# A change to a kernel

A Trainium2 kernel in raw Bass. Each change is traced through the code before it is run; then its result is given, and at the end why.

## The inputs

From the reference program:

~~~python
D_MODEL = 1024
BATCH = 1
SEQ = 1024
DEPTH = 1
DEC_BATCH = 8
DEC_SEQ = 4
PAST_LEN = 256
PAGE_SIZE = 128
MIX_WIDTH = D_MODEL
M_HEADS = 4
M_HEAD_DIM = MIX_WIDTH // 2 // M_HEADS
M_WIDTH = M_HEADS * M_HEAD_DIM
M_CHUNK = 64
A_HEADS = 8
A_HEAD_DIM = (MIX_WIDTH - M_WIDTH) // A_HEADS
A_WIDTH = A_HEADS * A_HEAD_DIM
IDX_HEADS = 8
IDX_DIM = 64
TOPK_MAX = 256
Q_BLOCK = 128
ROPE_THETA = 500000.0
ROT_FRACTION = 4
D_FF = -(-8 * D_MODEL // (3 * 256)) * 256
ALPHA = (2 * DEPTH) ** 0.25
BETA = (8 * DEPTH) ** -0.25
LN_EPS = 1e-5
IN_SPLITS = (M_WIDTH, M_WIDTH, M_WIDTH, M_WIDTH, M_HEADS, M_HEADS,
             A_WIDTH, A_WIDTH, A_WIDTH,
             IDX_HEADS * IDX_DIM, IDX_DIM, IDX_HEADS)
IN_DIM = sum(IN_SPLITS)
kernel_name = "hymba_mlstm_dsa_deepnorm_step"
_drawn_inputs = setup_inputs
def setup_inputs(seed: int = 0) -> dict:
    key = jax.random.key(seed)
    ks = jax.random.split(key, 24)
    n_pages = PAST_LEN // PAGE_SIZE
    n_used = DEC_BATCH * n_pages
    n_pool = n_used + n_used // 4
    nrm = lambda k, shape, scale: jax.random.normal(k, shape, jnp.float32) * scale
    f_bias = jnp.linspace(3.0, 6.0, M_HEADS, dtype=jnp.float32)
    b_gate = jnp.concatenate([nrm(ks[10], (DEPTH, M_HEADS), 0.1),
                              f_bias[None, :] + nrm(ks[11], (DEPTH, M_HEADS), 0.1)], axis=-1)
    return {
        "x_prompt": nrm(ks[0], (BATCH, SEQ, D_MODEL), 1.0),
        "x_sample": nrm(ks[1], (DEC_BATCH, DEC_SEQ, D_MODEL), 1.0),
        "cache_k": nrm(ks[2], (DEPTH, n_pool, PAGE_SIZE, A_HEADS, A_HEAD_DIM), 1.0),
        "cache_v": nrm(ks[3], (DEPTH, n_pool, PAGE_SIZE, A_HEADS, A_HEAD_DIM), 1.0),
        "cache_kidx": nrm(ks[4], (DEPTH, n_pool, PAGE_SIZE, IDX_DIM), 1.0),
        "state_C": nrm(ks[5], (DEPTH, DEC_BATCH, M_HEADS, M_HEAD_DIM, M_HEAD_DIM), 0.1),
        "state_n": nrm(ks[6], (DEPTH, DEC_BATCH, M_HEADS, M_HEAD_DIM), 0.1),
        "state_m": nrm(ks[7], (DEPTH, DEC_BATCH, M_HEADS), 1.0),
        "page_table": jax.random.permutation(ks[8], n_pool)[:n_used].reshape(DEC_BATCH, n_pages).astype(jnp.int32),
        "w_in": nrm(ks[9], (DEPTH, D_MODEL, IN_DIM), D_MODEL ** -0.5),
        "b_gate": b_gate,
        "w_out": nrm(ks[12], (DEPTH, MIX_WIDTH, D_MODEL), MIX_WIDTH ** -0.5 * BETA),
        "ln1_g": 1.0 + nrm(ks[13], (DEPTH, D_MODEL), 0.05),
        "ln1_b": nrm(ks[14], (DEPTH, D_MODEL), 0.02),
        "w_gate": nrm(ks[15], (DEPTH, D_MODEL, D_FF), D_MODEL ** -0.5),
        "w_up": nrm(ks[16], (DEPTH, D_MODEL, D_FF), D_MODEL ** -0.5),
        "w_down": nrm(ks[17], (DEPTH, D_FF, D_MODEL), D_FF ** -0.5 * BETA),
        "ln2_g": 1.0 + nrm(ks[18], (DEPTH, D_MODEL), 0.05),
        "ln2_b": nrm(ks[19], (DEPTH, D_MODEL), 0.02),
    }
def setup_inputs(seed=0):
    import zlib
    import numpy as np
    out = dict(_drawn_inputs(seed))
    spreads = {}
    factors = {'ln1_b': 2.748, 'ln2_b': 2.846}
    for name, (base, spread) in spreads.items():
        noise = np.random.default_rng([zlib.crc32(name.encode()), seed]).standard_normal(out[name].shape)
        drawn = base * np.exp(spread * noise) if base else spread * noise
        out[name] = __import__('jax').numpy.asarray(drawn.astype(out[name].dtype))
    for name, factor in factors.items():
        out[name] = (out[name] * factor).astype(out[name].dtype)
    return out
~~~

## The kernel

This version passes the check below. Parts that the changes do not touch are left out, as marked.

~~~python
import concourse.bass as bass
from concourse import mybir
from contextlib import ExitStack
F32 = mybir.dt.float32
F32R = mybir.dt.float32r
I32 = mybir.dt.int32
ALU = mybir.AluOpType
ACT = mybir.ActivationFunctionType
P = 128
D = 1024
KD = D // P
SEQ = 1024
NB, NT = 8, 4
SMP = NB * NT
T = SEQ + SMP
TILES = SEQ // P + 1
# ... lines 17 to 26 left out
MF = FF // P
# ... lines 28 to 34 left out
RING = 6
# ... lines 36 to 38 left out
def rows(i):
    return SMP if i == LAST else P
def build(nc, x_prompt, x_sample, cache_k, cache_v, cache_kidx, state_C, state_n, state_m, page_table,
# ... lines 42 to 47 left out
    with ctx:
        def sem(name):
            return ctx.enter_context(nc.semaphore(name))
# ... lines 51 to 110 left out
        wsplit = [put(f"w_split{u}", at, 2 * KD * HALF, F32R).rearrange("p (s k n) -> p s k n", s=2, k=KD)
                  for u, at in enumerate((mixT_at, mkT_at))]
        wraw = [put(f"w_unit{u}", at, KD * HALF).rearrange("p (k n) -> p k n", k=KD)
                for u, at in enumerate((kT_at + 2048, iqT_at))]
# ... lines 115 to 128 left out
        PS = [ctx.enter_context(nc.psum_tensor(f"bank{i}", [P, 512], F32)) for i in range(8)]
        square_in = sem("square_in")
        const_in = sem("const_in")
        x_in = [sem(f"x_in{s}") for s in range(3)]
        x_low = sem("x_low")
# ... lines 134 to 137 left out
        wcol_in = sem("wcol_in")
        filled, freed = sem("filled"), sem("freed")
        roped, rope_step = sem("roped"), sem("rope_step")
        stored = [sem(f"stored{s}") for s in range(STG)]
        scored = sem("scored")
        causal_done = sem("causal_done")
        topk_step, topk_turn = sem("topk_step"), sem("topk_turn")
        zeroed = sem("zeroed")
        wsel_done = sem("wsel_done")
        masks_done = sem("masks_done")
        big = ["iq", "ak", "aq", "av", "mv", "mk", "mq", "mo"]
# ... lines 149 to 155 stand in the diff
                out.append(("tm", g, u, i))
# ... lines 157 to 163 stand in the diff
        jobs += [("kxT", q) for q in range(4)] + [("idxd", g) for g in range(2)] + [("scd",)]
        for g in ("ak", "aq", "av", "mv"):
            jobs += tm_jobs(g, 0, g in ("ak", "aq")) + tm_jobs(g, 1, g in ("ak", "aq"))
        jobs += [("gate", w, c) for w in range(2) for c in range(3)]
        for g in ("mk", "mq", "mo"):
            jobs += [("fm", g, m, c) for m in range(4) for c in range(3)]
        pos = {job: n for n, job in enumerate(jobs)}
        fm_no = {job: n for n, job in enumerate(j for j in jobs if j[0] == "fm")}
        unit_end = {}
        for n, j in enumerate(jobs):
            if j[0] == "tm" and j[1] != "ik":
# ... lines 175 to 177 left out
        staged = [j for j in jobs if j[0] == "tm"]
        stage_no = {j: s for s, j in enumerate(staged)}
        rope_jobs = [j for j in staged if j[1] in ("iq", "ik", "ak", "aq")]
        rope_no = {j: r for r, j in enumerate(rope_jobs)}
# ... lines 182 to 186 left out
        idx_jobs = [j for j in jobs if j[0] == "idx"]
        idx_no = {j: r for r, j in enumerate(idx_jobs)}
        turned_into = dict(iq=iqT, ik=kiT, ak=kT, aq=qT)
        def tile_cols(i):
            return slice(i * P, i * P + rows(i))
# ... lines 192 to 212 left out
        for n, (i, h) in enumerate(steps2):
# ... lines 214 to 243 left out
        for n, (i, h) in enumerate(steps2):
            turned_before[n + 1] = turned_before[n] + 1 + (widths[i] > 512)
        def pe_attention(pe):
            pe.wait_ge(freed, len(jobs))
            def scores(n):
                i, h = steps2[n]
                lo = 64 * (h % 2)
                if n >= 2:
                    pe.wait_ge(att_masked, steps_before(n))
                for c in range(-(-widths[i] // 512)):
                    wd = min(512, widths[i] - 512 * c)
                    mm = pe.matmul(scores_bank(n, c)[:, 0:wd], qT[lo:lo + 64, h // 2, tile_cols(i)],
                                   kT[lo:lo + 64, h // 2, 512 * c:512 * c + wd], start=True, stop=True)
# ... lines 257 to 300 left out
        def dve_attention(dve):
# ... lines 302 to 309 left out
            for what, n in schedule:
                if what == "scores":
# ... lines 312 to 317 left out
                    for c in range(nc_):
                        wd = min(512, widths[i] - 512 * c)
                        dve.tensor_tensor_reduce(weights_slot(n)[:, 512 * c:512 * c + wd], scores_bank(n, c)[:, 0:wd],
                                                 mask_of(i)[:, 512 * c:512 * c + wd], 1.0, -3e38, ALU.add, ALU.max,
                                                 m8[:, c:c + 1]).then_inc(neg_step, 1)
                    base = sum(-(-widths[a] // 512) + 1 for a, _ in steps2[:n])
# ... lines 324 to 376 left out
        def sp_attention(sp):
            sp.wait_ge(filled, len(jobs))
            for i in range(TILES):
                r = rows(i)
# ... lines 381 to 385 left out
            for i in range(TILES):
                sp.dma_start(mv_tm[0:rows(i), i, :], mv_dram[i * P:i * P + rows(i), :]).then_inc(mv_loaded, 16)
            for n, dst in enumerate((mkT, mixT[:, 0:4, :], moT)):
# ... lines 389 to 481 left out
        def dve_samples(dve):
            for g in range(2):
# ... lines 484 to 494 left out
                for h in range(AH):
                    lo = 64 * (h % 2)
                    src = PS[6 + g][lo:lo + 64, :].rearrange("p (b q n) -> p b q n", b=4, q=4)
                    c = dve.tensor_copy(qT[lo:lo + 64, h // 2, SEQ + 16 * g:SEQ + 16 * g + 16]
# ... lines 499 to 508 left out
        for word in (kT_at, work0):
            sets.append([put(f"spread_{word}_{r}", word + r * T, T) for r in range(3)])
# ... lines 511 to 574 left out
        def dve_rows(dve):
            dve.wait_ge(freed, pos["gate", 1, 2] + 1)
# ... lines 577 to 586 left out
            dve.tensor_tensor_scan(b_row, not_first, lf, 0.0, ALU.mult, ALU.add)
            dve.tensor_tensor_scan(m_row[:, 0:SEQ], lf[:, 0:SEQ], ig[:, 0:SEQ], 0.0, ALU.add, ALU.max)\
                .then_inc(row_step, 1)
            dve.wait_ge(m_in, 16)
            for b in range(NB):
                c = slice(SEQ + NT * b, SEQ + NT * b + NT)
                dve.tensor_tensor_scan(m_row[:, c], lf[:, c], ig[:, c], m_prev[0:MH, LAST + b:LAST + b + 1],
                                       ALU.add, ALU.max).then_inc(row_step, 1)
            step = 3 + NB
            dve.wait_ge(row_step, step)
# ... lines 597 to 599 left out
            dve.wait_ge(row_step, step + 1)
            dve.tensor_tensor(b_row, b_row, m_row, ALU.subtract).then_inc(row_step, 1)
            dve.wait_ge(row_step, step + 2)
            dve.tensor_tensor(g_row[:, 0:SEQ].rearrange("h (c t) -> h c t", t=P),
                              b_row[:, 0:SEQ].rearrange("h (c t) -> h c t", t=P),
                              m_prev[0:MH, 0:LAST].unsqueeze(2).to_broadcast([MH, LAST, P]), ALU.add)
            dve.tensor_tensor(g_row[:, SEQ:T].rearrange("h (c t) -> h c t", t=NT),
                              b_row[:, SEQ:T].rearrange("h (c t) -> h c t", t=NT),
                              m_prev[0:MH, LAST:LAST + NB].unsqueeze(2).to_broadcast([MH, NB, NT]), ALU.add)\
# ... lines 609 to 619 left out
        def pe_columns(pe):
# ... lines 621 to 626 left out
            for c in range(CK):
                pe.transpose(PS[3][0:rows(c), c * MH:(c + 1) * MH], a_row[:, tile_cols(c)], ident[0:MH, 0:MH])
# ... lines 629 to 631 left out
        def pe_mlstm(pe):
# ... lines 633 to 639 left out
            def scores(h, s):
# ... lines 641 to 644 left out
                for i, c in enumerate(range(4 * s, min(4 * s + 4, CK))):
                    r = rows(c)
# ... lines 647 to 731 left out
        def act_mlstm(act):
# ... lines 733 to 742 left out
            def weights(h):
                wt = sets[h % 2][0]
                act.wait_ge(wt_arg, h + 1)
                for c in range(CK):
                    r = rows(c)
# ... lines 748 to 828 left out
        def dve_mlstm(dve):
            def argument(h):
                wt = sets[h % 2][0]
                dve.wait_ge(bc_freed, 9 * h + 3)
                dve.tensor_tensor(wt[:, 0:SEQ].rearrange("p (c t) -> p c t", t=P),
                                  wt[:, 0:SEQ].rearrange("p (c t) -> p c t", t=P),
                                  causal_t.unsqueeze(1).to_broadcast([P, LAST, P]), ALU.add)
                dve.tensor_tensor(wt[0:SMP, SEQ:T], wt[0:SMP, SEQ:T], new_mask_t, ALU.add).then_inc(wt_arg, 1)
# ... lines 837 to 845 left out
            def carry(h, s):
                gb = sets[h % 2][1]
                for i in range(2):
# ... lines 849 to 851 left out
                    if s < 2:
                        for e in range(2):
# ... lines 854 to 859 left out
                            else:
                                dve.wait_ge(cs_step, LAST * h + c)
                                u = dve.scalar_tensor_tensor(
                                    out=state[:, c, :], in0=state[:, c - 1, :], scalar=gb[:, (c + 1) * P - 1:(c + 1) * P],
                                    in1=bank[:, 2 * e * P:(2 * e + 2) * P], op0=ALU.mult, op1=ALU.add)
# ... lines 865 to 867 left out
                    else:
                        for b in range(4):
                            t = SEQ + NT * (4 * i + b) + NT - 1
                            x = c_smp[:, h % 2, 4 * i + b, :]
                            u = dve.scalar_tensor_tensor(out=x, in0=x, scalar=gb[:, t:t + 1],
                                                         in1=bank[:, b * P:(b + 1) * P], op0=ALU.mult, op1=ALU.add)
                    u.then_inc(cs_done, 1)
            def denominator(h, s):
# ... lines 876 to 885 left out
                if s == 2:
# ... lines 887 to 891 left out
                    dve.tensor_tensor(n_h, n_h, PS[7][:, P:P + NB], ALU.add).then_inc(n_final, 1)
# ... lines 893 to 928 left out
        gain, bias_ = (put(f"norm_{n}", HS0 + 4 * T + r * D, D) for r, n in enumerate(("gain", "bias")))
        wds = ws.rearrange("p (s k n) -> p s k n", s=2, k=2)
        norms = {}
        for name in ("first", "second"):
            norms[name] = {s: sem(f"{name}_{s}") for s in
                           ("gb_in", "stat", "var_in", "std", "shift", "centred", "gained", "normed", "nT", "nput")}
# ... lines 935 to 942 left out
        d_ps, d_added = sem("d_ps"), sem("d_added")
# ... lines 944 to 946 left out
        MD = D // P
        GROUPS = MF // 2
        def sp_out(sp):
# ... lines 950 to 957 left out
            with sp.Fori(1, MD // 2) as j:
                load(j)
        def sp_x_back(sp):
            sp.wait_ge(mix_lo, KD)
            for i in range(TILES):
                src = x_prompt[0, i * P:(i + 1) * P, :] if i < LAST else x_sample.rearrange("b t d -> (b t) d")
                sp.dma_start(x_tm[0:rows(i), i, :], src).then_inc(x_back, 16)
# ... lines 965 to 967 left out
        def pe_out(pe):
            pe.sem_inc(y_ps, 6)
            pe.sem_inc(turned, 6)
# ... lines 971 to 982 left out
            def turn(j, u):
                pe.wait_ge(y_put, j * 6 + (6 + 3 * u + 3))
                for g in range(3):
                    pe.wait_ge(added, j * 6 + (3 * u + g + 1))
                    for i in range(4 * g, min(4 * g + 4, TILES)):
                        mm = pe.transpose(PS[6 + (3 * u + g) % 2][0:rows(i), (i % 4) * P:(i % 4 + 1) * P],
# ... lines 989 to 991 left out
            with pe.Fori(0, MD // 2 - 1) as j:
# ... lines 993 to 996 left out
            product(MD // 2 - 1, 1)
            turn(MD // 2 - 1, 0)
            turn(MD // 2 - 1, 1)
        def act_out(act):
            act.sem_inc(y_put, 6)
# ... lines 1002 to 1017 left out
            with act.Fori(0, MD // 2 - 1) as j:
# ... lines 1019 to 1022 left out
            high(MD // 2 - 1, 1)
            empty(MD // 2 - 1, 0)
            empty(MD // 2 - 1, 1)
        def dve_out(dve):
            dve.sem_inc(added, 2)
            dve.sem_inc(o_lo, 2)
# ... lines 1029 to 1031 left out
            def add(j, u):
                for g in range(3):
# ... lines 1034 to 1041 left out
                    dve.scalar_tensor_tensor(out=x, in0=x, scalar=float(ALPHA), in1=y, op0=ALU.mult, op1=ALU.add)\
                        .then_inc(added, 1)
            def stat(j, u):
                for g in range(3):
                    dve.wait_ge(added, j * 6 + (2 + 3 * u + g + 1))
                    for i in range(4 * g, min(4 * g + 4, TILES)):
                        s = dve.bn_stats(stats[0:rows(i), i, bass.ds(j * 12 + 6 * u, 6)],
                                         x_tm[0:rows(i), i, bass.ds(j * (2 * P) + u * P, P)])
# ... lines 1050 to 1058 left out
            with dve.Fori(0, MD // 2 - 1) as j:
                add(j, 0)
                low(j + 1, 0)
                stat(j, 0)
                add(j, 1)
                low(j + 1, 1)
                stat(j, 1)
            add(MD // 2 - 1, 0)
            stat(MD // 2 - 1, 0)
            add(MD // 2 - 1, 1)
            stat(MD // 2 - 1, 1)
        NEEDS = [-(-(c + 1) * CH // P) for c in range(3)]
        def dve_x1(dve):
# ... lines 1072 to 1074 left out
            dve.wait_ge(col_stat, MD)
            for i in range(TILES):
                r = rows(i)
# ... lines 1078 to 1080 left out
            dve.tensor_scalar(rstd, moments[:, :, 1], float(EPS), None, ALU.add).then_inc(nm["var_in"], 1)
# ... lines 1082 to 1084 left out
            for i in range(TILES + 2):
                if i < TILES:
                    r = rows(i)
# ... lines 1088 to 1090 left out
                if i >= 2:
                    for g in range(2):
# ... lines 1093 to 1095 left out
                        hi, lo = (xs[:, s, 4 * g:4 * g + 4, tile_cols(i - 2)] for s in range(2))
                        dve.tensor_copy(hi, x).then_inc(x1_hi, 1)
                        dve.wait_ge(x1_hi, n + 1)
                        dve.tensor_tensor(lo, x, hi.bitcast(F32), ALU.subtract).then_inc(x1_lo, 1)
# ... lines 1100 to 1102 left out
        def pe_x1(pe, n):
            nm = norms["first"]
            i, g = divmod(n, 2)
            r = rows(i)
# ... lines 1107 to 1113 left out
        def act_x1(act):
            nm = norms["first"]
            act.wait_ge(nm["gb_in"], 32)
            for n in range(2 * TILES):
                i, g = divmod(n, 2)
                act.wait_ge(nm["nT"], n + 1)
                for k in range(4):
                    m = 4 * g + k
                    a = act.activation(y_acc[:, m, tile_cols(i)], PS[6 + n % 2][:, k * P:k * P + rows(i)], ACT.Identity,
                                       bias=bias_col[:, m:m + 1], scale=gain_col[:, m:m + 1])
                a.then_inc(nm["nput"], 1)
        def sp_ffn(sp):
# ... lines 1126 to 1134 left out
            with sp.Fori(0, GROUPS - 1) as g:
# ... lines 1136 to 1139 left out
            gate(GROUPS - 1, 1)
            sp.wait_ge(wd_lo, GROUPS)
            sp.dma_start(wdraw, wd[:, 2 * (GROUPS - 1):2 * GROUPS, :]).then_inc(wd_in, 16)
        def pe_down(pe, g, s, n, d, c):
            pe.wait_ge(d_added, g * (3 * MD) + (n + 1))
            for k in range(2):
                for a, b in PARTS:
                    mm = pe.matmul(PS[6 + n % 2][:, 0:CH], wds[:, a, k, d * P:(d + 1) * P],
                                   hs[:, 2 * s + k, b, c * CH:(c + 1) * CH],
                                   start=(k == 0 and (a, b) == PARTS[0]), stop=(k == 1 and (a, b) == PARTS[-1]))
            mm.then_inc(d_ps, 1)
        def dve_add(dve, g, n, d, c):
            y = y_acc[:, d, c * CH:(c + 1) * CH]
            dve.wait_ge(d_ps, g * (3 * MD) + (3 * MD + n + 1))
            dve.tensor_tensor(y, y, PS[6 + n % 2][:, 0:CH], ALU.add).then_inc(d_added, 1)
        def pe_ffn(pe):
# ... lines 1156 to 1175 left out
            def down(g, s):
                pe.wait_ge(wd_lo, g + 2)
                pe.wait_ge(h_lo2, g * 6 + 6)
                for d in range(MD):
                    for c in range(3):
                        pe_down(pe, g, s, 3 * d + c, d, c)
# ... lines 1182 to 1187 left out
            with pe.Fori(0, (GROUPS - 3) // 2) as j:
                body(j * 2 + 1, 1)
                body(j * 2 + 2, 0)
            body(GROUPS - 2, 1)
            body(GROUPS - 1, 0)
# ... lines 1193 to 1196 left out
        def act_ffn(act):
# ... lines 1198 to 1203 left out
            def high_down(g):
                act.wait_ge(wd_in, g * 16 + 16)
                act.wait_ge(d_ps, g * (3 * MD) + 3 * MD)
# ... lines 1207 to 1214 left out
            with act.Fori(0, GROUPS - 1) as g:
                body(g)
            body(GROUPS - 1, True)
        def dve_ffn(dve):
# ... lines 1219 to 1231 left out
            def add(g):
                for d in range(MD):
                    for c in range(3):
                        dve_add(dve, g, 3 * d + c, d, c)
            def body(g, s):
                hide(g, 0, s)
                add(g - 1)
# ... lines 1239 to 1244 left out
            with dve.Fori(0, (GROUPS - 3) // 2) as j:
                body(j * 2 + 1, 1)
                body(j * 2 + 2, 0)
            body(GROUPS - 2, 1)
            body(GROUPS - 1, 0)
        def pool_ffn(pool):
# ... lines 1251 to 1253 left out
            def low_down(g):
                pool.wait_ge(wd_hi, g + 1)
                pool.tensor_tensor(wds[:, 1], wdraw, wds[:, 0].bitcast(F32), ALU.subtract).then_inc(wd_lo, 1)
            pool.sem_inc(g_lo, 1)
            pool.sem_inc(wd_lo, 1)
            low(0, 0)
            with pool.Fori(0, GROUPS - 1) as g:
                low(g, 1)
                low(g + 1, 0)
                low_down(g)
            low(GROUPS - 1, 1)
# ... lines 1265 to 1277 stand in the diff
                        pe.wait_ge(nm["nput"], n - 3)
                    for k in range(4):
                        mm = pe.transpose(PS[n % 4][0:rows(i), k * P:(k + 1) * P], y_acc[:, 4 * g + k, tile_cols(i)], ident)
# ... lines 1281 to 1287 stand in the diff
        def act_y(act):
            nm = norms["second"]
            def centre(tiles):
                act.wait_ge(nm["shift"], tiles.stop)
                for i in tiles:
                    r = rows(i)
                    act.activation(y_tm[0:r, i, :], y_tm[0:r, i, :], ACT.Identity, bias=moments[0:r, i, 0:1],
                                   scale=rstd[0:r, i:i + 1]).then_inc(nm["centred"], 1)
            for c in range(3):
                for n in range(2 * BATCHES[c].start, 2 * BATCHES[c].stop):
                    i, g = divmod(n, 2)
                    act.wait_ge(nm["nT"], n + 1)
                    act.activation(y_tm[0:rows(i), i, 512 * g:512 * g + 512], PS[n % 4][0:rows(i), :], ACT.Copy)\
# ... lines 1301 to 1305 left out
        def dve_y(dve):
            nm = norms["second"]
            step = 0
            dve.memset(moments, 1.0).then_inc(nm["stat"], 1)
            def stat(c):
                nonlocal step
                for i in BATCHES[c]:
                    r = rows(i)
# ... lines 1314 to 1317 left out
                step += 2 if step == 0 else 1
                dve.wait_ge(nm["stat"], step)
                for i in BATCHES[c]:
                    r = rows(i)
                    s = dve.bn_aggr(moments[0:r, i, :], stats[0:r, i, 0:12])
                s.then_inc(nm["stat"], 1)
                step += 1
                dve.wait_ge(nm["stat"], step)
                t = slice(BATCHES[c].start, BATCHES[c].stop)
                dve.tensor_scalar(rstd[:, t], moments[:, t, 1], float(EPS), None, ALU.add).then_inc(nm["var_in"], 1)
                dve.wait_ge(nm["std"], c + 1)
                dve.reciprocal(rstd[:, t], rstd[:, t]).then_inc(nm["stat"], 1)
                step += 1
                dve.wait_ge(nm["stat"], step)
                for i in BATCHES[c]:
                    dve.scalar_tensor_tensor(out=moments[:, i, 0:1], in0=moments[:, i, 0:1], scalar=-1.0,
                                             in1=rstd[:, i:i + 1], op0=ALU.mult, op1=ALU.mult).then_inc(nm["shift"], 1)
            def scale(c):
                dve.wait_ge(nm["gb_in"], 32)
                for i in BATCHES[c]:
# ... lines 1338 to 1346 stand in the diff
                    scale(c - 1)
            stat(2)
# ... lines 1349 to 1355 stand in the diff
        def sp_phase5(sp):
            sp_out(sp)
            sp_ffn(sp)
            nm = norms["second"]
            sp.wait_ge(d_ps, 3 * MD * GROUPS)
# ... lines 1361 to 1367 stand in the diff
        def pe_phase5(pe):
            pe.wait_ge(gated, MH)
            pe.sem_inc(gu_ps, 6)
            pe.sem_inc(d_ps, 3 * MD)
            pe_out(pe)
            pe_ffn(pe)
            pe_y(pe)
        def act_phase5(act):
            act_out(act)
            high(act, 0, 0)
            act_std(act, norms["first"])
# ... lines 1379 to 1384 left out
        def dve_phase5(dve):
            dve.sem_inc(h_made, 3)
            dve.sem_inc(d_added, 2)
# ... lines 1388 to 1424 left out
        def _(sp):
            sp.dma_start(sq, c_square).then_inc(square_in, 16)
            def load_x(i):
                if i >= 3:
                    sp.wait_ge(filled, pos["xT", i - 3, 1] + 1)
                src = x_prompt[0, i * P:(i + 1) * P, :] if i < LAST else x_sample.rearrange("b t d -> (b t) d")
                sp.dma_start(xin[0:rows(i), i % 3, :], src).then_inc(x_in[i % 3], 16)
            win = w_in[0].rearrange("(k p) n -> p k n", p=P)
            def load_w(n):
                g, u = units[n]
                if n:
                    sp.wait_ge(w_lo, n)
                if n == 4:
                    sp.wait_ge(filled, pos["scd",] + 1)
                sp.dma_start(wraw[n >= 4], win[:, :, col[g] + HALF * u:col[g] + HALF * (u + 1)]).then_inc(w_in_s, 16)
# ... lines 1440 to 1453 stand in the diff
            load_w(2)
            sp.wait_ge(const_in, 16 * 5)
            with sp.Fori(0, NB * PAGES) as j:
                page = sp.value_load(ptab[0:1, bass.ds(j, 1)], min_val=0, max_val=cache_kidx.shape[1] - 1)
                for twin in range(2):
                    sp.dma_start(kix_flat[:, bass.ds(j * P + twin * IDX_D, IDX_D)],
                                 cache_kidx[0, bass.ds(page, 1)].rearrange("a p n -> (a p) n")).then_inc(kix_in, 16)
            def store(g, u, i):
                j = ("tm", g, u, i)
                s = stage_no[j] % STG
                if g in ("ak", "ik"):
                    sp.wait_ge(roped, rope_no[j] + 1)
                else:
                    sp.wait_ge(freed, pos[j] + 1)
                smp, prm = dict(ak=(k_sample, k_prompt), av=(v_sample, v_prompt), ik=(kidx_sample, kidx_prompt),
                                mv=(None, None))[g]
                if g == "mv":
                    dst = mv_dram[i * P:i * P + rows(i), :]
# ... lines 1472 to 1481 left out
                sp.dma_start(dst, stage[0:rows(i), s, 0:w]).then_inc(stored[s], 16)
# ... lines 1483 to 1493 left out
            for n in range(2, len(units)):
# ... lines 1495 to 1499 left out
                elif g != "aq":
                    for m in range(2 * u, 2 * u + 2):
                        for c in range(3):
                            f = fm_no["fm", g, m, c]
                            sp.wait_ge(freed, pos["fm", g, m, c] + 1)
                            sp.dma_start(fm_dram[("mk", "mq", "mo").index(g), m, :, c * CH:(c + 1) * CH],
                                         fstage[:, f % FST, :]).then_inc(fstored[f % FST], 16)
            for s in range(STG):
                sp.wait_ge(stored[s], 16 * seen[s])
            for s in range(FST):
                sp.wait_ge(fstored[s], 16 * (len(fm_no) // FST))
            sp_rest(sp)
        @block.tensor
        def _(pe):
            pe.wait_ge(square_in, 16)
            for n, job in enumerate(jobs):
                kind = job[0]
# ... lines 1517 to 1524 stand in the diff
                    if j == 0:
                        pe.wait_ge(x_in[i % 3], 16 * (i // 3 + 1))
                    for k in range(4):
                        mm = pe.transpose(bank[:, k * P:k * P + r], xin[0:r, i % 3, (4 * j + k) * P:(4 * j + k + 1) * P],
                                          ident[0:r, 0:r])
                elif kind == "tm":
                    _, g, u, i = job
                    if g == "ik":
                        pe.wait_ge(freed, pos["ikf", 2] + 1)
                        mm = pe.transpose(bank[0:rows(i), 0:NSM], kiT[0:NSM, tile_cols(i)], ident[0:NSM, 0:NSM])
                    else:
                        pe.wait_ge(w_lo, unit_no[g, u] + 1)
                        w = wsplit[unit_no[g, u] % 2]
                        pe.wait_ge(x_low, 2 * i + 2)
                        for k in range(KD):
                            for a, b in PARTS:
                                mm = pe.matmul(bank[0:rows(i), 0:HALF], xs1[:, a, k, tile_cols(i)], w[:, b, k, :],
                                               start=(k == 0 and (a, b) == PARTS[0]),
                                               stop=(k == KD - 1 and (a, b) == PARTS[-1]))
                elif kind == "ikf":
                    _, c = job
# ... lines 1546 to 1551 left out
                elif kind == "tr":
                    _, g, u, i = job
                    r = rows(i)
                    pe.wait_ge(roped, rope_no["tm", g, u, i] + 1)
                    s = stage_no["tm", g, u, i] % STG
                    for k in range(1 if g == "ik" else 2):
                        mm = pe.transpose(bank[:, k * P:k * P + r], stage[0:r, s, k * P:(k + 1) * P], ident[0:r, 0:r])
                elif kind == "idx":
                    _, i, h, c = job
                    wd = min(512, widths[i] - 512 * c)
                    if h == 0 and c == 0:
                        pe.wait_ge(freed, pos["tr", "ik", 0, i] + 1)
                    lo = 64 * (h % 2)
                    mm = pe.matmul(bank[:, 0:wd], iqT[lo:lo + 64, h // 2, tile_cols(i)],
                                   kiT[lo:lo + 64, 512 * c:512 * c + wd], start=True, stop=True)
                elif kind == "kxT":
                    _, q = job
# ... lines 1569 to 1572 left out
                elif kind == "idxd":
                    _, g = job
                    pe.wait_ge(freed, pos["kxT", 3] + 1)
# ... lines 1576 to 1585 left out
                elif kind == "scd":
                    pe.wait_ge(freed, pos["idxd", 1] + 1)
# ... lines 1588 to 1590 left out
                elif kind == "fm":
                    _, g, m, c = job
# ... lines 1593 to 1600 left out
                elif kind == "gate":
                    _, w, c = job
                    for k in range(KD):
                        for a, b in PARTS:
                            mm = pe.matmul(bank[0:MH, 0:CH], wgate_s[:, a, k, 4 * w:4 * w + 4],
                                           xs1[:, b, k, c * CH:(c + 1) * CH],
                                           start=(k == 0 and (a, b) == PARTS[0]),
                                           stop=(k == KD - 1 and (a, b) == PARTS[-1]))
                mm.then_inc(filled, 1)
            pe_rest(pe)
        @block.scalar
        def _(act):
            def high(n):
                act.wait_ge(w_in_s, 16 * (n + 1))
# ... lines 1615 to 1621 stand in the diff
                for unit in high_before.get(n, ()):
                    high(unit)
                    if unit == 1:
                        act.wait_ge(wsm_in, 32)
                        act.activation(wsm_s[:, 0], wsm[:, :, 0:NSM], ACT.Copy).then_inc(wsm_hi, 1)
                        act.activation(wgate_s[:, 0], wsm[:, :, NSM:80], ACT.Copy).then_inc(wsm_hi, 1)
                kind = job[0]
                bank = PS[n % RING]
                if kind == "tm":
                    _, g, u, i = job
                    s = stage_no[job]
                    if s >= STG:
                        last = staged[s - STG]
                        if last[1] in ("iq", "ik", "ak", "aq"):
                            act.wait_ge(filled, pos[("tr",) + last[1:]] + 1)
# ... lines 1637 to 1641 left out
                if kind == "xT":
                    _, i, j = job
                    out = act.activation(xs1[:, 0, 4 * j:4 * j + 4, tile_cols(i)],
                                         bank[:, :].rearrange("p (k n) -> p k n", k=4)[:, :, 0:rows(i)], ACT.Copy)
                elif kind == "tm":
                    _, g, u, i = job
                    r, st = rows(i), stage[:, stage_no[job] % STG, :]
# ... lines 1649 to 1655 left out
                elif kind == "ikf":
                    _, c = job
                    out = act.activation(kiT[0:NSM, c * CH:(c + 1) * CH], bank[0:NSM, 0:CH], ACT.Copy)
                elif kind == "tr":
                    _, g, u, i = job
                    r = rows(i)
                    if g == "ik":
                        out = act.activation(kiT[:, tile_cols(i)], bank[:, 0:r], ACT.Copy)
                    else:
                        if g == "ak":
                            act.wait_ge(w_lo, 4)
                        if g == "aq" and i == 0:
                            act.wait_ge(filled, pos["idxd", 1] + 1)
                        if i == LAST and g in ("iq", "aq"):
                            act.wait_ge(zeroed, 1)
                            for h in range(4 * u, 4 * u + 4):
                                lo, k = 64 * (h % 2), h // 2 - 2 * u
                                act.activation(
                                    qbd[lo:lo + 64, h // 2, :, NT * h:NT * h + NT],
                                    bank[lo:lo + 64, k * P:k * P + SMP].rearrange("p (b t) -> p b t", b=NB), ACT.Copy)
                        out = act.activation(turned_into[g][:, 2 * u:2 * u + 2, tile_cols(i)],
                                             bank[:, 0:HALF].rearrange("p (k n) -> p k n", k=2)[:, :, 0:r], ACT.Copy)
                elif kind == "idx":
                    _, i, h, c = job
                    wd = min(512, widths[i] - 512 * c)
                    out = act.activation(relu[:, idx_no[job] % 4, 0:wd], bank[:, 0:wd], ACT.Relu)
                elif kind == "kxT":
                    _, q = job
# ... lines 1684 to 1691 left out
                elif kind == "fm":
                    _, g, m, c = job
# ... lines 1694 to 1696 left out
                    out = act.activation(fstage[:, f % FST, :], bank[:, 0:CH],
                                         ACT.Sigmoid if g == "mo" else ACT.Copy,
                                         scale=float(P ** -0.5) if g == "mk" else 1.0)
                elif kind == "gate":
                    _, w, c = job
                    if w == 0 and c == 0:
                        act.wait_ge(const_in, 16 * 5)
                    out = act.activation(gates[0:MH, w, c * CH:(c + 1) * CH], bank[0:MH, 0:CH], ACT.Identity,
                                         bias=gate_b[0:MH, w:w + 1])
                out.then_inc(freed, 1)
            act_rest(act)
# ... lines 1708 to 1714 stand in the diff
                _, g, u, i = job
                r, hn = rows(i), 2 if g == "ik" else AH // 2
                s = stage[0:r, stage_no[job] % STG, 0:hn * AD].rearrange("p (h n) -> p h n", h=hn)
                t = ropet[0:r, 0:hn * 32].rearrange("p (h n) -> p h n", h=hn)
                cos = rope[0:r, i, 0, :].unsqueeze(1).to_broadcast([r, hn, 16])
                sin = rope[0:r, i, 1, :].unsqueeze(1).to_broadcast([r, hn, 16])
                pool.wait_ge(freed, pos[job] + 1)
                if steps:
                    pool.wait_ge(roped, steps)
                pool.tensor_tensor(t[:, :, 0:16], s[:, :, 0:16], cos, ALU.mult)
                pool.tensor_tensor(t[:, :, 16:24], s[:, :, 8:16], sin[:, :, 0:8], ALU.mult)
                pool.tensor_tensor(t[:, :, 24:32], s[:, :, 0:8], sin[:, :, 8:16], ALU.mult).then_inc(rope_step, 1)
                pool.wait_ge(rope_step, steps + 1)
                pool.tensor_tensor(s[:, :, 0:16], t[:, :, 0:16], t[:, :, 16:32], ALU.add).then_inc(roped, 1)
                steps += 1
            def low(n):
                pool.wait_ge(w_hi, n + 1)
# ... lines 1732 to 1742 stand in the diff
                if job == ("tm", "ik", 0, LAST):
                    pool.wait_ge(wcol_in, 16 * (NB + 1))
                    for g in range(2):
                        pool.tensor_scalar(wsel[:, g, :], wsel_mask[:, g, :], wcol[:, g:g + 1], None, ALU.mult)\
                            .then_inc(wsel_done, 1)
            for n in range(unit_no["aq", 1] + 3, len(units)):
                low(n)
            pool_rest(pool)
        @block.vector
# ... lines 1752 to 1760 stand in the diff
            for job in idx_jobs:
                _, i, h, c = job
                r = idx_no[job]
                wd = min(512, widths[i] - 512 * c)
                cols = slice(512 * c, 512 * c + wd)
                dve.wait_ge(freed, pos[job] + 1)
                src = relu[:, r % 4, 0:wd]
                w = iw[:, i, h:h + 1]
                if h == 0:
                    dve.tensor_scalar(score[i][:, cols], src, w, None, ALU.mult).then_inc(scored, 1)
                else:
                    dve.wait_ge(scored, idx_no["idx", i, h - 1, c] + 1)
                    dve.scalar_tensor_tensor(out=score[i][:, cols], in0=src, scalar=w, in1=score[i][:, cols],
                                             op0=ALU.mult, op1=ALU.add).then_inc(scored, 1)
                if h == AH - 1 and 512 * c + wd == widths[i]:
                    dve.wait_ge(scored, r + 1)
                    diag = score[i][:, widths[i] - P:widths[i]]
                    dve.tensor_tensor(diag, diag, causal, ALU.add).then_inc(causal_done, 1)
            dve.wait_ge(causal_done, n_sparse)
# ... lines 1780 to 1798 stand in the diff
                with_samples = TOPK_S // 8 if a == FIRST_SPARSE else 0
# ... lines 1800 to 1805 stand in the diff
            dve.memset(one_more, TAKEN).then_inc(topk_step, 1)
            step += 1
            dve.max(m8d, sd).then_inc(topk_step, 1)
            dve.wait_ge(topk_step, step + 1)
            dve.tensor_copy(one_more[:, 0:1], m8d[:, 0:1]).then_inc(topk_step, 1)
            dve.wait_ge(topk_step, step + 2)
            dve.match_replace(sd, one_more, sd, TAKEN).then_inc(topk_step, 1)
            dve.wait_ge(topk_step, step + 3)
            dve.tensor_scalar(sd, sd, -2e38, NEG, ALU.is_gt, ALU.mult).then_inc(masks_done, 1)
            dve_rest(dve)
_INS = ['x_prompt', 'x_sample', 'cache_k', 'cache_v', 'cache_kidx', 'state_C', 'state_n', 'state_m', 'page_table',
# ... lines 1817 to 1821 left out
def shape_constants():
# ... lines 1823 to 1834 left out
    pos = np.zeros((TILES, P), f)
    pos[:LAST] = np.arange(SEQ).reshape(LAST, P)
    pos[LAST] = PAST + r % NT
    inv = f(500000.0) ** (-(np.arange(half, dtype=f) / f(half)))
    ang = pos[:, :, None] * inv
# ... lines 1840 to 1852 left out
def kernel(**inputs):
# ... lines 1854 to 1860 left out
    given += [(f"shape_constant_{n}", _np.ascontiguousarray(a)) for n, a in enumerate(shape_constants())]
# ... lines 1862 to 1864 left out
    for i, shape in enumerate(_OUTS):
        args.append(nc.dram_tensor(f"out_{i}_dram", shape, F32, kind="ExternalOutput").ap())
    for i, shape in enumerate(_SCRATCH):
# ... lines 1868 to 1871 left out
~~~

## The check

Each version is built for the chip and then run in the instruction-level simulator with its race detector on. The run must end, and the outputs must be finite and agree with the reference within bounds. A version can fail by a data race, a semaphore race, a deadlock, NaN or inf, wrong values, a read of memory that it has not written, or a refusal by the build. The simulator fills memory that was never written with NaN and refuses most reads of bytes that still belong to an earlier tile.

## Change 1, to the kernel above

~~~diff
--- before.py
+++ after.py
@@ -149,7 +149,6 @@
         col = dict(iq=IQ, ak=AK, aq=AQ, av=AV, mv=MV, mk=MK, mq=MQ, mo=MO)
         units = [(g, u) for g in big for u in range(2)]
         unit_no = {unit: n for n, unit in enumerate(units)}
-        jobs = [("xT", i, j) for i in range(TILES) for j in range(2)]
         def tm_jobs(g, u, turned):
             out = []
             for i in range(TILES):
@@ -157,7 +156,13 @@
                 if turned and i >= 2:
                     out.append(("tr", g, u, i - 2))
             return out + ([("tr", g, u, TILES - 2), ("tr", g, u, TILES - 1)] if turned else [])
-        jobs += tm_jobs("iq", 0, True) + tm_jobs("iq", 1, True)
+        jobs, first_unit = [], tm_jobs("iq", 0, True)
+        for i in range(TILES):
+            jobs += [("xT", i, 0), ("xT", i, 1)]
+            if i >= 2:
+                jobs += first_unit[:2]
+                first_unit = first_unit[2:]
+        jobs += first_unit + tm_jobs("iq", 1, True)
         jobs += [("ikf", c) for c in range(3)] + tm_jobs("ik", 0, True)
         for i in range(FIRST_SPARSE, TILES - 1):
             jobs += [("idx", i, h, c) for h in range(AH) for c in range(-(-widths[i] // 512))]
@@ -1265,13 +1270,15 @@
             low_down(GROUPS - 1)
         DONE = [(c + 1) * CH // P for c in range(2)] + [TILES]
         BATCHES = [range(DONE[c - 1] if c else 0, DONE[c]) for c in range(3)]
-        FIRST_D = GROUPS - 1
+        LAST_GROUP = GROUPS - 1
+        BY_DVE = range(TILES - 2, TILES)
+        dve_normed = sem("dve_normed")
         def pe_y(pe):
             nm = norms["second"]
             pe.wait_ge(wd_lo, GROUPS + 1)
             pe.wait_ge(h_lo2, 6 * GROUPS)
             def turn(c):
-                pe.wait_ge(d_added, 3 * MD * FIRST_D + (2 + MD * (c + 1)))
+                pe.wait_ge(d_added, 3 * MD * LAST_GROUP + (2 + MD * (c + 1)))
                 for n in range(2 * BATCHES[c].start, 2 * BATCHES[c].stop):
                     i, g = divmod(n, 2)
                     if n >= 4:
@@ -1281,7 +1288,7 @@
                     mm.then_inc(nm["nT"], 1)
             for c in range(3):
                 for d in range(MD):
-                    pe_down(pe, FIRST_D, 0, MD * c + d, d, c)
+                    pe_down(pe, LAST_GROUP, 0, MD * c + d, d, c)
                     if d == 2 and c:
                         turn(c - 1)
             turn(2)
@@ -1338,9 +1345,12 @@
                     y = y_tm[0:rows(i), i, :]
                     dve.wait_ge(nm["centred"], i + 1)
                     dve.tensor_tensor(y, y, gain[0:rows(i), :], ALU.mult).then_inc(nm["gained"], 1)
+                    if i in BY_DVE:
+                        dve.wait_ge(nm["gained"], i + 1)
+                        dve.tensor_tensor(y, y, bias_[0:rows(i), :], ALU.add).then_inc(dve_normed, 1)
             for c in range(3):
                 for d in range(MD):
-                    dve_add(dve, FIRST_D, MD * c + d, d, c)
+                    dve_add(dve, LAST_GROUP, MD * c + d, d, c)
                     if d == 4 and c:
                         stat(c - 1)
                 if c:
@@ -1349,7 +1359,7 @@
             scale(2)
         def pool_y(pool):
             nm = norms["second"]
-            for i in range(TILES):
+            for i in range(BY_DVE.start):
                 pool.wait_ge(nm["gained"], i + 1)
                 y = y_tm[0:rows(i), i, :]
                 pool.tensor_tensor(y, y, bias_[0:rows(i), :], ALU.add).then_inc(nm["normed"], 1)
@@ -1361,7 +1371,10 @@
             sp.dma_start(gain, ln2_g[0].partition_broadcast(P)).then_inc(nm["gb_in"], 16)
             sp.dma_start(bias_, ln2_b[0].partition_broadcast(P)).then_inc(nm["gb_in"], 16)
             for i in range(TILES):
-                sp.wait_ge(nm["normed"], i + 1)
+                if i in BY_DVE:
+                    sp.wait_ge(dve_normed, i - BY_DVE.start + 1)
+                else:
+                    sp.wait_ge(nm["normed"], i + 1)
                 dst = y_prompt[0, i * P:(i + 1) * P, :] if i < LAST else y_sample.rearrange("b t d -> (b t) d")
                 sp.dma_start(dst, y_tm[0:rows(i), i, :]).then_inc(y_stored, 16)
             sp.wait_ge(y_stored, 16 * TILES)
@@ -1440,14 +1453,15 @@
             for i in range(3):
                 load_x(i)
             load_w(0)
-            for i in range(3, TILES):
-                load_x(i)
+            load_x(3)
             sp.dma_start(rope, c_rope).then_inc(const_in, 16)
             sp.dma_start(small, c_small).then_inc(const_in, 16)
             sp.dma_start(crow[0:MH, :], c_rows).then_inc(const_in, 16)
             sp.dma_start(ptab[:, :], page_table.rearrange("(a b) n -> a (b n)", a=1)).then_inc(const_in, 16)
             sp.dma_start(gate_b[0:MH, :], b_gate[0, :].rearrange("(w h) -> h w", w=2),
                          allow_slow_non_contiguous=True).then_inc(const_in, 16)
+            for i in range(4, TILES):
+                load_x(i)
             sp.dma_start(wsm[:, :, 0:NSM], win[:, :, IK:IK + NSM]).then_inc(wsm_in, 16)
             sp.dma_start(wsm[:, :, NSM:80], win[:, :, MI:MI + 8]).then_inc(wsm_in, 16)
             load_w(1)
@@ -1517,8 +1531,9 @@
                 bank = PS[n % RING]
                 if n >= RING:
                     pe.wait_ge(freed, n - RING + 1)
-                    if n - RING < 2 * TILES:
-                        pe.wait_ge(x_low, n - RING + 1)
+                    if jobs[n - RING][0] == "xT":
+                        _, i, j = jobs[n - RING]
+                        pe.wait_ge(x_low, 2 * i + j + 1)
                 if kind == "xT":
                     _, i, j = job
                     r = rows(i)
@@ -1615,7 +1630,7 @@
                 if n >= 2:
                     act.wait_ge(filled, unit_end[n - 2] + 1)
                 act.activation(wsplit[n % 2][:, 0], wraw[n >= 4], ACT.Copy).then_inc(w_hi, 1)
-            high_before = {6: [0], 2 * TILES: [1]}
+            high_before = {6: [0], pos["tm", "iq", 0, 6]: [1]}
             for n in range(2, len(units)):
                 high_before.setdefault(unit_end[n - 2] + 1, []).append(n)
             for n, job in enumerate(jobs):
@@ -1708,7 +1723,6 @@
         @block.gpsimd
         def _(pool):
             pool.memset(qbd, 0.0).then_inc(zeroed, 1)
-            pool.wait_ge(const_in, 16 * 5)
             steps = 0
             def rope_tile(job):
                 nonlocal steps
@@ -1732,11 +1746,14 @@
                 hi, lo = wsplit[n % 2][:, 0], wsplit[n % 2][:, 1]
                 pool.tensor_tensor(lo, wraw[n >= 4], hi.bitcast(F32), ALU.subtract).then_inc(w_lo, 1)
             low(0)
+            pool.wait_ge(const_in, 16 * 5)
+            for i in range(6):
+                rope_tile(("tm", "iq", 0, i))
             low(1)
             for part, (w, ws_) in enumerate(((wsm[:, :, 0:NSM], wsm_s), (wsm[:, :, NSM:80], wgate_s))):
                 pool.wait_ge(wsm_hi, part + 1)
                 pool.tensor_tensor(ws_[:, 1], w, ws_[:, 0].bitcast(F32), ALU.subtract).then_inc(wsm_lo, 1)
-            for job in rope_jobs:
+            for job in rope_jobs[6:]:
                 rope_tile(job)
                 if job[3] == LAST and job[1] != "ik":
                     low(unit_no[job[1], job[2]] + 2)
@@ -1752,9 +1769,10 @@
         def _(dve):
             for n in range(2 * TILES):
                 i, j = divmod(n, 2)
-                dve.wait_ge(freed, n + 1)
+                job_no = pos["xT", i, j]
+                dve.wait_ge(freed, job_no + 1)
                 hi, lo = (xs1[:, s, 4 * j:4 * j + 4, tile_cols(i)] for s in range(2))
-                dve.tensor_tensor(lo, PS[n % RING][:, :].rearrange("p (k n) -> p k n", k=4)[:, :, 0:rows(i)],
+                dve.tensor_tensor(lo, PS[job_no % RING][:, :].rearrange("p (k n) -> p k n", k=4)[:, :, 0:rows(i)],
                                   hi.bitcast(F32), ALU.subtract).then_inc(x_low, 1)
             dve.wait_ge(square_in, 16)
             dve.wait_ge(const_in, 16 * 5)
@@ -1780,19 +1798,21 @@
             dve.wait_ge(freed, pos["scd",] + 1)
             sd, m8d = scd[0:SMP, :], m8[0:SMP, 24:32]
             dve.tensor_tensor(sd[:, PAST:SC_W], sd[:, PAST:SC_W], new_mask, ALU.add).then_inc(topk_step, 1)
-            dve.wait_ge(topk_step, 1)
-            step = 1
+            dve.sem_inc(topk_step, 3)
+            step = 4
+            dve.wait_ge(topk_step, step)
             def rounds(count, streams):
                 nonlocal step
                 n = len(streams)
                 with dve.Fori(0, count) as rnd:
-                    for best, row in streams:
+                    for u, (best, row) in enumerate(streams):
+                        dve.wait_ge(topk_step, rnd * (2 * n) + (step + u + 1 - n))
+                        dve.sem_inc(topk_turn, 1)
                         dve.max(best, row).then_inc(topk_step, 1)
                     for u, (best, row) in enumerate(streams):
                         dve.wait_ge(topk_step, rnd * (2 * n) + (step + 1 + u))
                         dve.sem_inc(topk_turn, 1)
                         dve.match_replace(row, best, row, TAKEN).then_inc(topk_step, 1)
-                    dve.wait_ge(topk_step, rnd * (2 * n) + (step + 2 * n))
                 step += 2 * n * count
             for a in range(FIRST_SPARSE, TILES - 1, 3):
                 streams = [(m8[:, 8 * u:8 * u + 8], score[a + u]) for u in range(3)]
@@ -1800,6 +1820,7 @@
                 if with_samples:
                     rounds(with_samples, streams + [(m8d, sd)])
                 rounds(TOPK // 8 - with_samples, streams)
+            dve.wait_ge(topk_step, step)
             for i in range(FIRST_SPARSE, TILES - 1):
                 dve.tensor_scalar(score[i], score[i], -2e38, NEG, ALU.is_gt, ALU.mult).then_inc(masks_done, 1)
             one_more = m8[0:SMP, 0:8]
~~~

### Trace

1. Hunks in order.
- `jobs`: the `xT` jobs are interleaved with unit `iq,0`; `pos`, `filled`, `freed` and banks `n % RING` shift.
- `FIRST_D` becomes `LAST_GROUP` (same value); new `BY_DVE = range(7, 9)` and semaphore `dve_normed`.
- `dve_y.scale` adds `bias_` for tiles 7 and 8; `pool_y` covers 0..6; `sp_phase5` waits on `dve_normed`.
- SP: the five `const_in` loads move between `load_x(3)` and `load_x(4..8)`.
- PE: the bank-reuse wait on `x_low` is keyed by job kind.
- ACT: `high(1)` moves to `pos["tm","iq",0,6]`.
- Pool: the `const_in` wait follows `low(0)`; six ropes precede `low(1)`.
- DVE: `x_low` loop uses `pos`.
- DVE top-k: `topk_step` +3, waits at each `max`, extra `topk_turn`, final wait.

2. New job list. `first_unit` is tm0, tm1, tm2, tr0, tm3, tr1, tm4, tr2, tm5, tr3, tm6, tr4, tm7, tr5, tm8, tr6, tr7, tr8. Positions:
- 0–5: xT of tiles 0–2; 6 tm0, 7 tm1
- 8, 9 xT3; 10 tm2, 11 tr0
- 12, 13 xT4; 14 tm3, 15 tr1
- 16, 17 xT5; 18 tm4, 19 tr2
- 20, 21 xT6; 22 tm5, 23 tr3
- 24, 25 xT7; 26 tm6, 27 tr4
- 28, 29 xT8; 30 tm7, 31 tr5
- 32 tm8, 33–35 tr6–8; 36 first `iq,1` job.

3. Bank reuse. Does PE overwrite an xT bank before DVE reads it? Job 14 reuses bank 2 of job 8 (xT3,0): waits `freed>=9`, `x_low>=7`. DVE n=6 reads `PS[8 % 6]` and posts the seventh increment. Job 35 reuses job 29's bank and waits `x_low>=18`, the last. DVE reads after `freed >= job_no+1`, so ACT has left that bank. tm_i waits `x_low >= 2i+2`; tm7 (30) and tm8 (32) follow their xT jobs. Closed by `pe.wait_ge(x_low, 2 * i + j + 1)`.

4. Can job 6 start? It needs `w_lo>=1`: ACT runs `high(0)` before job 6 on `w_in_s>=16`, `load_w(0)` is issued after `load_x(0..2)` with no wait, and Pool runs `low(0)` first, now without the `const_in` wait. `low` reads only `wraw` and `wsplit`.

5. Ropes and constants. tr0 (11) needs `roped>=1`, hence `const_in>=80`. SP issues the constants after `load_x(3)`, whose wait is `filled>=2`. `load_x(4..8)` wait `filled >= 4, 6, 10, 14, 18`; their users sit at 12, 16, 20, 24, 28, each later than the job waited on. Per-slot `x_in` counts stay at one load in flight, since each waits for the slot's previous reader.

6. `load_w(1)` and `high(1)`. SP reaches `load_w(1)` after `filled>=18`, with `w_lo>=1` protecting `wraw[0]`. PE jobs up to 17 need ropes 0, 1 and `freed` up to 12, none behind ACT job 26. ACT at 26 waits `w_in_s>=32`, then `wsm_in>=32`; both are issued. `load_w(2)` waits `w_lo>=2`, so `w_in_s` has one DMA in flight. Pool ropes 0–5 need `freed>=23`, before job 26. Then come `low(1)`, the `wsm` lows on `wsm_hi`, and rope 6 on `freed>=27`. tr4 (27) needs `roped>=5`, tr5 `>=6`, tr6 (33) `>=7`: all reachable. No cycle.

7. Stage slots. ACT on tm_s waits `filled >= pos[tr of s-STG]+1`. The relative order of tm and tr is unchanged, and tr(i-2) follows tm_i, so with `STG>=3` the awaited job precedes the current one. `STG` is left out. The addresses of `xin` against `stage`, `iqT`, `ropet` and `wsplit[0]`, now written while `xin` is live, are also left out; `wsplit[0]` was already written at job 6.

8. Rope numbering: `rope_jobs[:6]` are tm iq,0 tiles 0..5, matching the six explicit calls. `steps` runs on unbroken.

9. Top-k counts. After the mask add (1) and `sem_inc(…, 3)` the value is 4. Can `wait_ge(topk_step, 4)` be met otherwise? Both increments are required and nothing else increments beforehand; 3 alone is insufficient. The Trainium skill, PSUM page, warns that a sequencer increment is no completion signal, but the 1 is attached to the add itself. No wait at value 1 or 3 precedes it.

10. First `rounds`, n=4, step=4. rnd 0 max waits are 1, 2, 3, 4; all are already passed after the wait on 4. The maxes make 5..8; match u waits 5+u and posts 9+u. rnd 1: max u waits 8+4+u+1-4 = 9+u, exactly match u of rnd 0, which rewrote the row and read `best`. Is "9 reached" match 0 and not a later max? The same page gives VectorE's queue as strict FIFO, and max u of rnd 1 is issued only after 9+u. All increments come from DVE. Match u overwriting its row after max u read it is closed by the wait 5+u.

11. Boundary n=4 to n=3 (tiles 2, 3, 4 with samples, if `FIRST_SPARSE` is 2, as six tiles in threes imply). With S the new step, the last matches are S-3 (stream 0), S-2, S-1, S (`sd`). New max waits are S-2, S-1, S, each at or beyond its own stream's match. Stream 0 waits one later than needed, which is safe.

12. Boundary n=3 to n=3 on new tiles: waits are S-2+u, the last match of old stream u, which read `m8[:, 8u:8u+8]` that the new max overwrites. The new rows were ordered by `causal_done`.

13. After the loops `wait_ge(topk_step, step)` covers all matches before the `is_gt` passes, the `one_more` memset and `max(m8d, sd)`. The later step+1.. counts are relative and unchanged. `topk_turn` gets twice the increments; no printed line waits on it, and the remainder is left out.

14. Final norm. For i=7: the multiply posts `gained` 8, DVE waits 8, the add posts `dve_normed` 1; i=8 gives 9 and 2. SP waits 1 and 2. `bias_` is loaded under `gb_in`, and `scale` opens with `wait_ge(gb_in, 32)`, covering both DMAs. Operands are SBUF fp32 from partition 0, rows 128 or 32, legal for VectorE. Pool's waits 1..7 and SP's `normed` waits 1..7 match seven increments. Pool and DVE only read `bias_`, and their bias adds touch different tiles of `y_tm`. With CH = 352, `DONE` = 2, 5, 9, so both tiles fall in `scale(2)`. `dve_normed` is one more semaphore, and the total is not printed.

15. Weighing. No printed line gives a race, cycle or wrong count. The riskiest new access is the `max` of round r+1 reading the row that `match_replace` just rewrote; it is closed by `dve.wait_ge(topk_step, rnd * (2 * n) + (step + u + 1 - n))`. The bank reuse of step 3 comes next. What stays open lies in left-out lines: buffer addresses under the interleave and any use of `topk_turn`. The forecast is a pass.

Verdict before the run: it passes the check (chance of passing: 72 in 100).

### Result

The version passed the check.

## Why change 1 passed

A near version deadlocked:

~~~text
DeadlockException: Deadlock detected!
simulate(): machine quiescent with 29 timeline(s) still parked — deadlock:
  core 0 I-10311: parked on SemWait { wait: SyncWait { sync_type: semaphore, id: 120, ant_name: Some("filled"), wait_mode: sem_ge_imm, wait_value: Some(7), wait_reg: None }, receive_overhead_ns: 8 }
  core 0 I-1117: parked on SemWait { wait: SyncWait { sync_type: semaphore, id: 108, ant_name: Some("w_lo"), wait_mode: sem_ge_imm, wait_value: Some(1), wait_reg: None }, receive_overhead_ns: 12 }
[cut]
~~~

From that version to this one (the hunks that bear on the fault; 3 others are left out):

~~~diff
--- before.py
+++ after.py
@@ -1454,6 +1454,5 @@
                 load_x(i)
             load_w(0)
-            for i in range(3, TILES):
-                load_x(i)
+            load_x(3)
             sp.dma_start(rope, c_rope).then_inc(const_in, 16)
             sp.dma_start(small, c_small).then_inc(const_in, 16)
@@ -1462,4 +1461,6 @@
             sp.dma_start(gate_b[0:MH, :], b_gate[0, :].rearrange("(w h) -> h w", w=2),
                          allow_slow_non_contiguous=True).then_inc(const_in, 16)
+            for i in range(4, TILES):
+                load_x(i)
             sp.dma_start(wsm[:, :, 0:NSM], win[:, :, IK:IK + NSM]).then_inc(wsm_in, 16)
             sp.dma_start(wsm[:, :, NSM:80], win[:, :, MI:MI + 8]).then_inc(wsm_in, 16)
@@ -1723,5 +1724,4 @@
         def _(pool):
             pool.memset(qbd, 0.0).then_inc(zeroed, 1)
-            pool.wait_ge(const_in, 16 * 5)
             steps = 0
             def rope_tile(job):
@@ -1747,4 +1747,5 @@
                 pool.tensor_tensor(lo, wraw[n >= 4], hi.bitcast(F32), ALU.subtract).then_inc(w_lo, 1)
             low(0)
+            pool.wait_ge(const_in, 16 * 5)
             for i in range(6):
                 rope_tile(("tm", "iq", 0, i))
~~~

The tightest place is the start, where unit `iq,0` now runs among the `xT` jobs. Job 6 runs `pe.wait_ge(w_lo, unit_no[g, u] + 1)`. The rule comes from the code: each engine runs its stream in order, so nothing a job needs may stand behind a wait on a later job.

In the near version Pool held `pool.wait_ge(const_in, 16 * 5)` before `low(0)`, and SP issued the five constants after all `load_x`. `load_x(6)` waits for `filled` 10, while PE stopped at job 6 with `filled` at 6. The message fits: I-1117 on `w_lo` 1 is likely PE at job 6, and I-10311 on `filled` 7 is likely ACT waiting for that job. In the original kernel the same lines were safe because all 18 `xT` jobs came first, and the highest such wait was `filled` 12.

In the passing version the constants follow `load_x(3)`, which waits only for `filled` 2, and the Pool wait follows `low(0)`. The SP move is the essential line. With the Pool move alone, job 11 would need `roped` 1, hence the constants, behind `load_x(7)` at `filled` 14 (not run).

On a chip. No chip run of this version is shown, and a pass in the simulator leaves that open.

The trace in hindsight. Steps 4 and 5 decided it: `low(0)` freed from the `const_in` wait, and the constants issued behind `filled` 2 only. Step 15 ranked the top-k `max` as the riskiest access, while the near version's run shows the fault that occurred was the `const_in` cycle. Step 7 rested on left-out `STG` and addresses, step 11 on a guessed `FIRST_SPARSE`, step 13 on unseen uses of `topk_turn`, and step 14 on an inferred `CH`. In the simulator the pass settles that `STG` gives no cycle, that the interleave gives no detected overlap with `xin`, and that the extra `topk_turn` increments break no wait.

To carry over. When jobs are interleaved earlier in a shared job list, recompute every `pos`-derived wait on the DMA-issuing engine, and check that each load an early job needs (here the constants behind `low(0)` and the first rope) is issued before any wait on a later job.
